# A change to a kernel

A Trainium2 kernel in raw Bass. Each change is traced through the code before it is run; then its result is given, and at the end why.

## The inputs

From the reference program:

~~~python
D_MODEL = 2048
BATCH = 1
SEQ = 256
DEPTH = 2
HEAD_DIM = 64
DIFF_HEADS = 8
DIFF_QK = 2 * DIFF_HEADS * HEAD_DIM
DIFF_V_DIM = 2 * HEAD_DIM
DIFF_V = DIFF_HEADS * DIFF_V_DIM
Q_BLOCK = 128
SWA_Q_HEADS = 16
SWA_KV_HEADS = 2
SWA_GROUP = SWA_Q_HEADS // SWA_KV_HEADS
SWA_WINDOW = 128
SWA_BLOCK = 128
SWA_Q = SWA_Q_HEADS * HEAD_DIM
SWA_KV = SWA_KV_HEADS * HEAD_DIM
EVEN_SPLITS = [DIFF_QK, DIFF_QK, DIFF_V, SWA_Q, SWA_KV, SWA_KV]
EVEN_IN = sum(EVEN_SPLITS)
MIX_WIDTH = DIFF_V + SWA_Q
LRU_WIDTH = D_MODEL
LRU_BLOCKS = 8
LRU_BLOCK_DIM = LRU_WIDTH // LRU_BLOCKS
CONV_WIDTH = 4
LRU_C = 8.0
D_FF = 4 * D_MODEL
N_EVEN = (DEPTH + 1) // 2
N_ODD = DEPTH // 2
EPS = 1e-6
DEPTH_2 = 1
ATTN_WIDTH = D_MODEL // 2
SSM_WIDTH = D_MODEL - ATTN_WIDTH
HEAD_DIM_2 = 128
N_HEADS = ATTN_WIDTH // HEAD_DIM_2
ROT_DIM = HEAD_DIM_2 // 4
ROPE_THETA = 500000.0
DILATED_PATTERNS = ((128, 1), (512, 4), (2048, 16))
ATT_BLOCK = 128
SSM_GROUP = 16
SSM_STATE = 64
DT_MIN = 1e-3
def setup_inputs(seed=0):
    out = dict(first_inputs(seed))
    for name, value in second_inputs(seed + 1).items():
        if name != "x":
            out[name + "_2"] = value
    return out
def setup_inputs(seed=0):
    import zlib
    import numpy as np
    out = dict(_drawn_inputs(seed))
    spreads = {}
    factors = {'even_sinks': 3.428,
     'odd_gate_b': 8.0,
     'norm1_g_2': 8.0,
     'a_re_2': 64.0,
     'a_im_2': 57.04,
     'log_dt_2': 64.0,
     'b_re_2': 64.0,
     'b_im_2': 64.0,
     'c_re_2': 64.0,
     'c_im_2': 64.0,
     'b_glu_2': 28.19,
     'norm2_g_2': 7.657,
     'final_g_2': 7.766}
    for name, (base, spread) in spreads.items():
        noise = np.random.default_rng([zlib.crc32(name.encode()), seed]).standard_normal(out[name].shape)
        drawn = base * np.exp(spread * noise) if base else spread * noise
        out[name] = __import__('jax').numpy.asarray(drawn.astype(out[name].dtype))
    for name, factor in factors.items():
        out[name] = (out[name] * factor).astype(out[name].dtype)
    return out
~~~

## The kernel

This version passes the check below. Parts that the changes do not touch are left out, as marked.

~~~python
from collections import namedtuple
from contextlib import ExitStack, contextmanager
import math
import numpy as np
import concourse.bass as bass
from concourse import mybir
F32 = mybir.dt.float32
F32R = mybir.dt.float32r
ALU = mybir.AluOpType
ACT = mybir.ActivationFunctionType
AX_X = mybir.AxisListType.X
P = 128
SEQ = 256
M = SEQ // P
D = 2048
KT = D // P
CH = 512
KU = 2
UNIT = KU * CH
NCH = D // CH
RAW_SLOTS, RING, AHEAD = 6, 5, 3
# ... lines 22 to 26 left out
HALF = SEQ // 2
# ... lines 28 to 32 left out
C_ARE, C_AIM, C_LDT = 256, 288, 320
# ... lines 34 to 37 left out
SEMAPHORES = {
# ... lines 39 to 54 left out
    "unit_used": "tensor: the products with a unit are done, its hi and lo slots are free",
    "half_used": "tensor: the products of a chunk's first token tile are done",
    "half_free_act": "scalar has read a chunk's first token tile out of PSUM",
    "half_free_dve": "vector has read a chunk's first token tile out of PSUM",
    "psum_free_act": "scalar has read a chunk out of its PSUM pair",
    "psum_free_dve": "vector has read a chunk out of its PSUM pair",
    "staged": "vector: a chunk is staged for its turn (squared, gelu or rotary applied)",
# ... lines 62 to 67 stand in the diff
    "rs_ready": "vector: its reciprocal, the stage's rms factors",
    "gain_loaded0": "an even chunk of a gain is on all partitions (16 a chunk)",
    "gain_loaded1": "the same for an odd chunk",
    "gain_used": "vector: it is multiplied in",
    "x_ready": "vector: a chunk of the residual stream (of a token tile, in a lead with a norm) is up to date",
# ... lines 73 to 166 left out
Pending = namedtuple("Pending", "kind ps to width")
class Tally:
    def __init__(self):
        self.n, self.turn, self.stride, self.evacuated_by = {}, None, {}, None
    def add(self, name, k=1):
        self.n[name] = self.n.get(name, 0) + k
        return self.at(name)
    def any(self, name, back=0):
        return self.n.get(name, 0) > back
    def at(self, name, back=0):
        value = self.n.get(name, 0) - back
        return value if self.turn is None or not self.stride.get(name) else self.turn * self.stride[name] + value
    @contextmanager
    def loop(self, turn, trips, **stride):
        before = dict(self.n)
        self.turn, self.stride = turn, stride
        yield
        self.turn, self.stride = None, {}
# ... lines 185 to 188 left out
def build(nc, i, out):
# ... lines 190 to 200 left out
    with ExitStack() as ctx:
        base = 18688
        K = 1024
        def at(name, offset, shape, dt=F32):
            return nc.alloc_sbuf_tensor_at(name, [P] + shape, dt, offset=base + int(offset * K))
# ... lines 206 to 212 stand in the diff
        col = at("col", 168, [3 * P])
# ... lines 214 to 251 left out
        pair = [ctx.enter_context(nc.psum_tensor(f"pair{k}", [P, M, CH], F32)) for k in range(2)]
        turn_ps = ctx.enter_context(nc.psum_tensor("turn_ps", [P, 4, SEQ], F32))
        misc_ps = ctx.enter_context(nc.psum_tensor("misc_ps", [P, 2, CH], F32))
        scratch_b = nc.dram_tensor("scratch_b", (8, P, 4 * P), F32).ap()
        scratch_c = nc.dram_tensor("scratch_c", (8, P, 5 * P), F32).ap()
        scratch_r = nc.dram_tensor("scratch_r", (8, P, 8 * HALF), F32).ap()
        sems = {name: ctx.enter_context(nc.semaphore(name)) for name in SEMAPHORES}
        SS, SSX, TOT, ROOT, RPOST, RS, LAM = 0, 8, 16, 18, 20, 22, 24
# ... lines 260 to 265 stand in the diff
        BU, Y_LAST, GLU, OUT_SSM, OUT_ATT = 13, 61, 64, 72, 88
        ITEMS = [(pr, m) for pr in range(4) for m in range(M)]
# ... lines 268 to 292 left out
        def batch_step(slot, after):
            for b, (_, end, _) in enumerate(BATCHES):
                k = 16 + 2 * end - 1
                if FIRST + 2 * k + (k >= 24) + 5 + after == slot:
                    return b
            return None
# ... lines 299 to 308 stand in the diff
                self.eng, self.T = eng, Tally()
            @contextmanager
            def loop(self, trips, **stride):
                with self.eng.Fori(0, trips) as turn:
                    with self.T.loop(turn, trips, **stride):
                        yield turn
            def nothing(self, *_, **__):
# ... lines 316 to 322 stand in the diff
                return 4 if prev.kind == "rope" or prev.kind == "gelu" == kind else min(3, units - 2)
            def lead_psum(self, k):
                if k % 3 == 0:
                    return [turn_ps[:, 2 * h].rearrange("p (k s) -> p k s", s=P) for h in range(2)]
                ps = (pair[1], misc_ps)[k % 3 - 1]
                return [ps[:, h, 0:SEQ].rearrange("p (k s) -> p k s", s=P) for h in range(2)]
            def late_psum(self, p, plain=False):
                if plain and p == 2:
                    return [turn_ps[:, 2 * h:2 * h + 2] for h in range(2)]
                ps = (pair[1], misc_ps, None, pair[1])[p] if plain else (pair[1], misc_ps)[p - 2]
                return [ps[:, h].rearrange("p (k s) -> p k s", s=SEQ) for h in range(2)]
            HALF = {"psum_free_act": "half_free_act", "psum_free_dve": "half_free_dve"}
# ... lines 335 to 337 left out
        class Sync(Program):
            def setup(self):
# ... lines 340 to 356 left out
                ):
                    sp.dma_start(dst, src).then_inc(sems["loaded"], 16)
# ... lines 359 to 373 left out
            def unit(self, src, width=CH):
                u = self.T.n.get("unit", 0)
                if self.T.turn is not None or u >= RAW_SLOTS:
                    self.eng.wait_ge(sems["lo_ready"], self.T.at("unit", RAW_SLOTS - 1))
                dst = raw[:, u % RAW_SLOTS].rearrange("p (t n) -> p t n", n=width)
                self.eng.dma_start(dst, src).then_inc(sems[f"raw{u % RAW_SLOTS}"], 16)
                self.T.add("unit")
            def chunk(self, kind, w, units=8, width=CH, lead=None, slot=None, prep=None, **_):
                src, t0, col0 = w
                if lead and lead.kind == "post":
                    self.T.add("x_ready", len(TILES))
                cols = slice(col0, col0 + width) if isinstance(col0, int) else bass.ds(col0, width)
                for j in range(units):
                    if self.preloaded:
                        self.preloaded -= 1
                        continue
                    each = UNIT // width
                    k = each * j
                    tiles = slice(t0 + k, t0 + k + each) if isinstance(t0, int) else bass.ds(t0 + k, each)
                    self.unit(src[:, tiles, cols], width)
                    if prep is not None:
                        self.prepare(prep, j)
                    if slot is not None:
                        self.mix_at(slot + j)
# ... lines 398 to 470 left out
            def final(self):
                for m in range(M):
                    for who, n in (("out_ready_act", 0), ("out_ready_dve", 3), ("out_ready_act", 1), ("out_ready_dve", 2)):
                        self.eng.wait_ge(sems[who], self.T.add(who))
                        cols = slice(n * CH, (n + 1) * CH)
                        self.eng.dma_start(out_v[:, m, cols], acc[:, m, cols]).then_inc(sems["stored"], 16)
                self.eng.wait_ge(sems["stored"], 16 * 4 * M)
        class Scalar(Program):
# ... lines 479 to 492 left out
            def conv(self):
# ... lines 494 to 498 left out
                if T.turn is not None or u >= RING:
                    self.eng.wait_ge(sems["unit_used"], T.at("unit", RING - 1))
                nc.scalar.activation(hi[:, r], raw[:, slot], ACT.Copy).then_inc(sems["hi_ready"], 1)
                T.add("unit")
            def evac(self, kind, ps, m, dst=None, width=CH):
# ... lines 504 to 508 left out
                if by == "psum_free_act":
                    if m == 0:
                        self.eng.wait_ge(sems["turned"], T.at("turned"))
                        if kind == "gelu":
                            self.eng.wait_ge(sems["staged"], T.at("staged"))
                        self.eng.wait_ge(sems["half_used"], T.at("half_used"))
# ... lines 515 to 520 stand in the diff
                        for c in range(2):
                            a = nc.scalar.activation(stg[:, m, P + 64 * c:P + 64 * c + 64],
# ... lines 523 to 529 stand in the diff
                if kind == "gelu":
                    self.eng.wait_ge(sems[by], T.at(by))
                    nc.scalar.activation(tmp[:], stg[:], ACT.Square).then_inc(sems["gelu_a"], 1)
                    T.add("gelu_a")
                if kind in ("relu2", "rope"):
                    T.add("staged")
            def gelu_finish(self):
                T = self.T
                self.eng.wait_ge(sems["gelu_b"], T.add("gelu_b"))
                nc.scalar.activation(tmp[:], tmp[:], ACT.Tanh, scale=GELU_3 / 2).then_inc(sems["gelu_a"], 1)
                T.add("gelu_a")
                T.add("staged")
            def square_sums(self, n):
                self.eng.wait_ge(sems["psum_free_dve"], self.T.at("psum_free_dve"))
# ... lines 544 to 549 left out
            def split(self, to):
                T = self.T
                T.add("turned")
                if to[0] == "conv":
                    self.eng.wait_ge(sems["turned"], T.at("turned"))
                    self.eng.wait_ge(sems["split_done"], T.at("split_done"))
# ... lines 556 to 562 left out
                elif to[0] in ("plain", "halves"):
                    self.eng.wait_ge(sems["turned"], T.at("turned"))
# ... lines 565 to 569 left out
                    a.then_inc(sems["split_done"], 1)
                elif to[0] is not None:
                    self.eng.wait_ge(sems["turned"], T.at("turned"))
                    nc.scalar.activation(to[0], turn_ps[:], ACT.Copy).then_inc(sems["split_hi"], 1)
                    T.add("split_hi")
                T.add("split_done")
            def split_conv(self, to):
                T, done = self.T, "conv_done" if to[0] == "conv" else "lru_z"
                self.eng.wait_ge(sems[done], T.add(done))
                nc.scalar.activation(ht_h[:, to[1]:to[1] + 4], conv_o[:], ACT.Copy, scale=1.0 if to[0] == "conv" else 0.5
                                     ).then_inc(sems["split_hi"], 1)
                T.add("split_hi")
            def chunk(self, kind, w, units=8, width=CH, prev=None, lead=None, to=None, dst=None, n=0, ss=True,
                      more=False, final=False, gate=None, lru=None, constant=False, slot=None, slot1=None, prep=None, bank=0,
                      stage=None, tail=False, parts=(), xlead=None, **_):
                T, ps = self.T, pair[bank]
                T.add("pe", units)
                if lead and lead.kind != "plain":
# ... lines 588 to 591 left out
                    self.evac(kind, ps, 0, dst, width)
                    self.conv()
# ... lines 594 to 600 stand in the diff
                            self.evac(kind, ps, 0, dst, width)
                        self.conv()
# ... lines 603 to 624 left out
                        if j == 3 and final and n < NCH - 1:
                            for k in ((0, 1) if n == 0 else (n + 1,)):
# ... lines 627 to 632 stand in the diff
                            self.gelu_finish()
                        if j == 2 and constant:
                            self.lru_constant()
                        if j in (1, 2) and gate is not None:
                            self.gate(gate, j - 1)
                        if j == 4 and lru is not None:
# ... lines 639 to 644 stand in the diff
                if tail:
                    nc.scalar.activation(unused, eps_col, ACT.Sqrt)
                    return
                if final:
# ... lines 649 to 656 stand in the diff
                if q % 2:
                    self.eng.wait_ge(sems["staged"], self.T.at("staged"))
                nc.scalar.dma_start(gains[q % 2], src.partition_broadcast(P)).then_inc(sems[f"gain_loaded{q % 2}"], 16)
            def lead(self, lead):
# ... lines 661 to 663 left out
                if lead.kind in ("first", "plain"):
                    self.root(D)
                    self.eng.wait_ge(sems["rs_ready"], self.T.add("rs_ready"))
            def post_lead(self, lead):
# ... lines 668 to 691 left out
                self.eng.wait_ge(sems["rs_ready"], T.add("rs_ready"))
            def out_square(self, m):
                T, free = self.T, ("half_free_dve", "psum_free_dve")[m]
                self.eng.wait_ge(sems[free], T.at(free))
# ... lines 696 to 707 left out
                self.eng.wait_ge(sems["psum_free_dve"], self.T.at("psum_free_dve"))
# ... lines 709 to 717 left out
                    self.eng.wait_ge(sems["turned"], T.add("turned"))
# ... lines 719 to 722 left out
                    a.then_inc(sems["split_hi"], 1)
# ... lines 724 to 733 left out
                    self.eng.wait_ge(sems["turned"], T.add("turned"))
# ... lines 735 to 738 left out
                    a.then_inc(sems["split_hi"], 1)
# ... lines 740 to 749 left out
                self.eng.wait_ge(sems["turned"], T.add("turned"))
# ... lines 751 to 758 left out
                    a.then_inc(sems["split_hi"], 1)
# ... lines 760 to 762 left out
                    self.eng.wait_ge(sems["psum_free_dve"], T.at("psum_free_dve", 3 - n))
# ... lines 764 to 784 left out
            def gate(self, c, g):
                T, ps = self.T, (pair[1], misc_ps)[g]
                self.eng.wait_ge(sems["unit_used"], self.gates_done - 1 + g)
# ... lines 788 to 871 left out
                self.eng.wait_ge(sems["unit_used"], self.T.at("pe"))
# ... lines 873 to 976 left out
                self.eng.wait_ge(sems["unit_used"], self.glu_base + 4 * half + 4)
# ... lines 978 to 1017 left out
                    self.eng.wait_ge(sems["rs_ready"], T.add("rs_ready"))
# ... lines 1019 to 1021 left out
        class Vector(Program):
# ... lines 1023 to 1037 left out
            def conv(self):
# ... lines 1039 to 1042 left out
                self.eng.wait_ge(sems["hi_ready"], T.at("unit", -1))
                nc.vector.tensor_tensor(lo[:, r], raw[:, slot], hi[:, r].bitcast(F32),
                                        ALU.subtract).then_inc(sems["lo_ready"], 1)
                T.add("unit")
            def evac(self, kind, ps, m, dst=None, width=CH, pe=None):
# ... lines 1048 to 1052 left out
                if by == "psum_free_act":
                    if m == 0:
                        return
                    if kind == "relu2":
                        self.eng.wait_ge(sems[by], T.at(by))
                        nc.vector.tensor_tensor(stg[:], stg[:], stg[:], ALU.mult).then_inc(sems["staged"], 1)
# ... lines 1059 to 1067 left out
                if m == 0:
                    if kind == "up":
                        self.eng.wait_ge(sems["psum_free_act"], T.at("psum_free_act"))
                    self.eng.wait_ge(sems["half_used"], T.at("half_used"))
                else:
# ... lines 1073 to 1078 stand in the diff
                    a = nc.vector.tensor_tensor(dst[:, m], ps[:, m], dst[:, m], ALU.add)
                a.then_inc(sems[by if m else self.HALF[by]], 1)
            def gelu_finish(self):
                T = self.T
                self.eng.wait_ge(sems["gelu_a"], T.add("gelu_a"))
                nc.vector.scalar_tensor_tensor(stg[:], tmp[:], 1.0, stg[:], ALU.add, ALU.mult).then_inc(sems["staged"], 1)
                T.add("staged")
            def rope(self):
# ... lines 1087 to 1093 left out
                ins.then_inc(sems["dve_step"], 1)
                self.eng.wait_ge(sems["dve_step"], self.T.add("dve_step"))
                nc.vector.tensor_tensor(x1, q[:, 0], q[:, 1], ALU.subtract)
                ins = nc.vector.tensor_tensor(x2, q[:, 2], q[:, 3], ALU.add)
                ins.then_inc(sems["staged"], 1)
                self.T.add("staged")
            def split(self, to):
# ... lines 1101 to 1104 left out
                if to[0] == "lru":
                    self.eng.wait_ge(sems["turned"], T.at("turned"))
# ... lines 1107 to 1115 left out
                if to[0] is None:
                    self.eng.wait_ge(sems["turned"], T.at("turned"))
                    a = nc.vector.tensor_copy(to[1], turn_ps[:, 0:to[1].shape[1]])
                else:
# ... lines 1120 to 1125 stand in the diff
                if j:
                    self.eng.wait_ge(sems["dve_step"], T.n["tap_at"])
# ... lines 1128 to 1135 left out
                    a.then_inc(sems["dve_step"], 1)
# ... lines 1137 to 1141 left out
            def split_conv(self, to):
                T, kind, t0 = self.T, *to
                self.eng.wait_ge(sems["split_hi"], T.add("split_hi"))
# ... lines 1145 to 1149 left out
                a.then_inc(sems["split_done"], 1)
            def chunk(self, kind, w, units=8, width=CH, prev=None, lead=None, to=None, dst=None, n=0, ss=True,
                      more=False, final=False, gate=None, lru=None, constant=False, slot=None, slot1=None, bank=0,
                      stage=None, tail=False, parts=(), xlead=None, **_):
                T, ps = self.T, pair[bank]
                T.add("pe", units)
                if lead and lead.kind != "plain":
# ... lines 1157 to 1160 left out
                    self.evac(kind, ps, 0, dst, width)
                    self.conv()
# ... lines 1163 to 1169 stand in the diff
                            if at_j == j and what == "split":
                                self.late_lo(xlead, p, True)
                        if lead and j == units - 3:
                            self.eng.wait_ge(sems["squared"], T.add("squared", 4))
                            self.norm_factor(SSX, RS, "rs_ready")
# ... lines 1175 to 1180 left out
                        if j == (0 if units == 4 else 3) and stage is not None and n:
# ... lines 1182 to 1187 stand in the diff
                            self.split_conv(prev.to)
# ... lines 1189 to 1194 left out
                        if j == 5 and lru is not None:
# ... lines 1196 to 1201 stand in the diff
                    return
# ... lines 1203 to 1209 stand in the diff
                self.lo_part(lead, 0)
# ... lines 1211 to 1219 left out
            def post_lead(self, lead):
# ... lines 1221 to 1249 left out
                halves = st(SSX, 8).rearrange("p (m n) -> p m n", m=M)[:, :, 0:2]
                nc.vector.tensor_reduce(st(TOT, M), halves, AX_X, ALU.add).then_inc(sems["tot_ready"], 1)
                T.add("tot_ready")
# ... lines 1253 to 1259 stand in the diff
                self.eng.wait_ge(sems["squared"], T.add("squared"))
# ... lines 1261 to 1265 left out
                nc.vector.reciprocal(st(RPOST + m), st(ROOT + m)).then_inc(sems["dve_step"], 1)
                self.eng.wait_ge(sems["dve_step"], T.add("dve_step"))
            def apply_gain(self, n):
                T, cols = self.T, slice(n * CH, (n + 1) * CH)
# ... lines 1270 to 1282 left out
            def tile_lo(self, lead, p, m):
                T, src, tok = self.T, self.lead_psum(TILES.index((p, m))), slice(m * P, (m + 1) * P)
                T.add("turned", 2)
                for h in range(2):
                    self.eng.wait_ge(sems["split_hi"], T.add("split_hi"))
# ... lines 1288 to 1292 left out
                    a.then_inc(sems["split_done"], 1)
# ... lines 1294 to 1305 left out
                    ins.then_inc(sems["dve_step"], 1)
                    self.eng.wait_ge(sems["dve_step"], T.add("dve_step"))
            def residual(self, p, m):
                T, cols = self.T, slice(p * CH, (p + 1) * CH)
# ... lines 1310 to 1319 left out
                    self.eng.wait_ge(sems["split_hi"], T.add("split_hi"))
# ... lines 1321 to 1325 left out
                    a.then_inc(sems["split_done"], 1)
# ... lines 1327 to 1332 left out
                    self.eng.wait_ge(sems["split_hi"], T.add("split_hi"))
# ... lines 1334 to 1342 left out
                    a.then_inc(sems["split_done"], 1)
# ... lines 1344 to 1348 left out
                nc.vector.tensor_scalar(z[2], lam, -1.0, None, ALU.mult).then_inc(sems["dve_step"], 1)
                self.eng.wait_ge(sems["dve_step"], T.add("dve_step"))
# ... lines 1351 to 1353 left out
                nc.vector.tensor_scalar(z[3], z[1], 2.0, None, ALU.add).then_inc(sems["dve_step"], 1)
                self.eng.wait_ge(sems["dve_step"], T.add("dve_step"))
                nc.vector.reciprocal(z[4], z[3]).then_inc(sems["dve_step"], 1)
                self.eng.wait_ge(sems["dve_step"], T.add("dve_step"))
                nc.vector.tensor_tensor(z[3], z[1], z[4], ALU.mult).then_inc(sems["dve_step"], 1)
                self.eng.wait_ge(sems["dve_step"], T.add("dve_step"))
                nc.vector.tensor_tensor(z[4], z[3], z[3], ALU.mult).then_inc(sems["dve_step"], 1)
                self.eng.wait_ge(sems["dve_step"], T.add("dve_step"))
                nc.vector.tensor_scalar(z[5], z[4], 1.0 / 17, None, ALU.mult).then_inc(sems["dve_step"], 1)
                self.eng.wait_ge(sems["dve_step"], T.add("dve_step"))
                for odd in (15, 13, 11, 9, 7, 5, 3):
                    ins = nc.vector.scalar_tensor_tensor(z[5], z[5], 1.0 / odd, z[4], ALU.add, ALU.mult)
                    ins.then_inc(sems["dve_step"], 1)
                    self.eng.wait_ge(sems["dve_step"], T.add("dve_step"))
                nc.vector.scalar_tensor_tensor(z[5], z[5], 1.0, z[3], ALU.add, ALU.mult).then_inc(sems["dve_step"], 1)
                self.eng.wait_ge(sems["dve_step"], T.add("dve_step"))
                nc.vector.tensor_scalar(z[6], lam, 0.0, 8.0, ALU.min, ALU.mult).then_inc(sems["dve_step"], 1)
                self.eng.wait_ge(sems["dve_step"], T.add("dve_step"))
# ... lines 1372 to 1400 left out
                                                   ).then_inc(sems["dve_step"], 1)
                    self.eng.wait_ge(sems["dve_step"], self.T.add("dve_step"))
# ... lines 1403 to 1422 left out
                a.then_inc(sems["dve_step"], 1)
                self.eng.wait_ge(sems["dve_step"], T.add("dve_step"))
                nc.vector.tensor_reduce(st(LAMS, 2), probs[:, 0, :, 0:64], AX_X, ALU.add).then_inc(sems["lam_dot"], 1)
                nc.vector.tensor_scalar(subg[:], subg[:], 1.0 - LAMBDA_INIT, None, ALU.mult)
                nc.vector.tensor_scalar(nsink, sink[:], -1.0, None, ALU.mult).then_inc(sems["dve_step"], 1)
                self.eng.wait_ge(sems["dve_step"], T.add("dve_step"))
# ... lines 1429 to 1438 left out
                    mk.unsqueeze(1).to_broadcast([P, 2, keys]), ALU.mult, ALU.add).then_inc(sems["dve_step"], 1)
                self.eng.wait_ge(sems["dve_step"], T.add("dve_step"))
                a = nc.vector.tensor_reduce(st(MAXN + q, 2), scores[:, b, :, 0:keys], AX_X, ALU.max, negate=True)
                if kind == "window":
                    a.then_inc(sems["dve_step"], 1)
                    self.eng.wait_ge(sems["dve_step"], T.add("dve_step"))
# ... lines 1445 to 1452 left out
                                            ALU.add).then_inc(sems["dve_step"], 1)
                    self.eng.wait_ge(sems["dve_step"], T.add("dve_step"))
# ... lines 1455 to 1457 left out
                    nc.vector.reciprocal(st(r, 2), st(SUMS + q, 2)).then_inc(sems["dve_step"], 1)
                    self.eng.wait_ge(sems["dve_step"], T.add("dve_step"))
                    nc.vector.tensor_scalar(pb, sc[:, 0], st(r), None, ALU.mult)
                    nc.vector.tensor_tensor(st(r + 1), st(r + 1), st(LAM), ALU.mult).then_inc(sems["dve_step"], 1)
                    self.eng.wait_ge(sems["dve_step"], T.add("dve_step"))
# ... lines 1463 to 1686 left out
            def gained(self, n):
                T, cols = self.T, slice(n * CH, (n + 1) * CH)
# ... lines 1689 to 1713 left out
        class Tensor(Program):
# ... lines 1715 to 1722 left out
            def unit(self, x, ps, t0, first, last, width, tokens=(0, 1)):
                T, each, (xh, xl) = self.T, UNIT // width, x
                r = T.n.get("unit", 0) % RING
                if 0 in tokens:
                    self.eng.wait_ge(sems["lo_ready"], T.at("unit", -1))
# ... lines 1728 to 1736 left out
                if 1 in tokens:
                    mm.then_inc(sems["unit_used"], 1)
# ... lines 1739 to 1741 left out
            def pair_free(self):
                T, last = self.T, self.last_by
                for name in ("psum_free_act", "psum_free_dve"):
                    if name == last:
                        self.eng.wait_ge(sems[self.HALF[name]], T.at(self.HALF[name]))
                    elif T.any(name):
                        self.eng.wait_ge(sems[name], T.at(name))
            def other_half_free(self):
                if self.last_by:
                    self.eng.wait_ge(sems[self.last_by], self.T.at(self.last_by))
            last_by = None
            def turn(self, prev):
                self.eng.wait_ge(sems[self.STAGED[prev.kind]], self.T.at(self.STAGED[prev.kind]))
                self.eng.wait_ge(sems["split_done"], self.T.at("split_done"))
                tiles = prev.to[2] if len(prev.to) > 2 else 4
                for k in range(tiles):
                    for m in range(M):
                        a = nc.tensor.transpose(turn_ps[:, k, m * P:(m + 1) * P], stg[:, m, k * P:(k + 1) * P],
                                                ident[:])
                a.then_inc(sems["turned"], 1)
                self.T.add("turned")
                self.T.add("split_done")
# ... lines 1764 to 1769 stand in the diff
                    self.pair_free()
                if prep == 8:
# ... lines 1772 to 1777 left out
                end = 4 if tail else 2
# ... lines 1779 to 1781 left out
                for group in groups:
                    whole = len(group) == 1
                    for m in range(1 if whole else M):
                        if m and 0 in group:
                            self.other_half_free()
# ... lines 1787 to 1793 stand in the diff
                                if (m, j) in ((0, 3), (1, 0)):
# ... lines 1795 to 1802 left out
                            self.unit(x, ps, self.tile(x_tiles, width, j), j == 0, j == units - 1, width,
# ... lines 1804 to 1829 left out
                self.last_by = self.BY[kind]
                T.add(self.last_by)
# ... lines 1832 to 1837 stand in the diff
            def turn_x(self, p):
# ... lines 1839 to 1841 left out
                self.eng.wait_ge(sems["psum_free_dve"], T.at("psum_free_dve"))
# ... lines 1843 to 1845 left out
                for h in range(2):
# ... lines 1847 to 1850 left out
                    a.then_inc(sems["turned"], 1)
                T.add("turned", 2)
                T.add("split_done", 2)
            def turn_late(self, p):
# ... lines 1855 to 1858 left out
                for h in range(2):
# ... lines 1860 to 1863 left out
                    a.then_inc(sems["turned"], 1)
# ... lines 1865 to 1923 left out
            def gates(self, c):
# ... lines 1925 to 1928 left out
                for g in range(2):
                    ps, r = (pair[1], misc_ps)[g], T.n["unit"] % RING
# ... lines 1931 to 1956 left out
            def head_scores(self, k):
# ... lines 1958 to 1963 left out
                for s in range(2):
                    half = slice(64 * s, 64 * s + 64)
# ... lines 1966 to 2125 left out
            def glu(self, prev):
                T = self.T
                for half in range(2):
# ... lines 2129 to 2133 left out
                    for kk in range(4):
# ... lines 2135 to 2139 left out
                        for e in range(4):
                            cols = slice(e * P, (e + 1) * P)
                            for k in range(KU):
                                t = KU * Y_ORDER[kk] + k
                                first, last = kk == 0 and k == 0 and e % 2 == 0, kk == 3 and k == KU - 1
# ... lines 2145 to 2157 left out
        class Pool(Program):
# ... lines 2159 to 2173 left out
            def s5_params(self, step):
# ... lines 2175 to 2183 left out
                are, aim = col[:, C_ARE:C_ARE + 32], col[:, C_AIM:C_AIM + 32]
# ... lines 2185 to 2256 left out
            def glu(self, prev):
# ... lines 2258 to 2264 stand in the diff
                    self.prepare(prep)
                if slot is not None:
                    for j in range(units):
                        self.mix_at(slot + j)
            def prepare(self, g):
# ... lines 2270 to 2310 left out
                nc.gpsimd.tensor_tensor(cb, cb, t2, ALU.subtract).then_inc(sems["c_scaled"], 1)
# ... lines 2312 to 2319 left out
        XT, HT = (xt_h, xt_l), (ht_h, ht_l)
        def acc_cols(n):
            return acc[:, :, n * CH:(n + 1) * CH]
        def x_cols(n):
            return xres[:, :, n * CH:(n + 1) * CH]
        def ht_part(j):
            return ht_h[:, 4 * j:4 * j + 4], ht_l[:, 4 * j:4 * j + 4]
# ... lines 2327 to 2338 stand in the diff
                    e.s5_params(1)
# ... lines 2340 to 2349 left out
        def swiglu_group(e, g, hidden, lead=None, last=False):
            prev = None
            for j in range(hidden):
                c = g * D + j * CH
                first = lead is not None and j == 0
# ... lines 2355 to 2468 left out
~~~

## The check

Each version is built for the chip and then run in the instruction-level simulator with its race detector on. The run must end, and the outputs must be finite and agree with the reference within bounds. A version can fail by a data race, a semaphore race, a deadlock, NaN or inf, wrong values, a read of memory that it has not written, or a refusal by the build. The simulator fills memory that was never written with NaN and refuses most reads of bytes that still belong to an earlier tile. The race detector takes semaphore waits and drains, with what follows from them, as order. Queue order serves between TensorE's matmuls and transposes, except in the row-tile case below; on another engine it does not order a compute instruction's write after an earlier compute instruction's read, whatever the distance. It also counts as data races, when nothing orders them, two engines on one PSUM bank and 32-partition quadrant, reads included; two matmuls from different row tiles of one tiling mode into one bank and quadrant; and two Pool instructions in which different Q7 cores both read or both write the same 16 partitions, the cores being counted from each operand's start partition. A wait on an engine's compute instruction covers its earlier compute instructions. Most reads of SBUF or PSUM bytes last written under another tensor's name are refused, padding included.

## Change 1, to the kernel above

~~~diff
--- before.py
+++ after.py
@@ -62,6 +62,8 @@
     "turned": "tensor: a staged chunk, or a part of x, is turned in PSUM",
     "split_hi": "scalar: the hi part of turned features is written",
     "split_done": "vector: their lo part too (or scalar: they are copied), the turned PSUM is free",
+    "flip_read": "scalar: the right halves of a chunk that comes out turned are in stg",
+    "summed": "vector: the two halves of a chunk that comes out turned are added up, its four banks are free",
     "squared": "scalar: sums of squares of a chunk, or of a token tile of it, are written, tmp is free",
     "tot_ready": "vector: the tokens' sums of squares are added up",
     "root_ready": "scalar: root of the mean square + eps",
@@ -206,7 +208,8 @@
         raw = at("raw", 0, [RAW_SLOTS, UNIT])
         hi = at("hi", 24, [RING, UNIT], F32R)
         lo = at("lo", 44, [RING, UNIT], F32R)
-        xt_h, xt_l = at("xt_h", 64, [KT, SEQ], F32R), at("xt_l", 80, [KT, SEQ], F32R)
+        xt_hl = at("xt_hl", 64, [2, KT, SEQ], F32R)
+        xt_h, xt_l = xt_hl[:, 0], xt_hl[:, 1]
         ht_h, ht_l = at("ht_h", 96, [KT, SEQ], F32R), at("ht_l", 112, [KT, SEQ], F32R)
         xres, acc = at("xres", 128, [M, D]), at("acc", 144, [M, D])
         stg, tmp = at("stg", 160, [M, CH]), at("tmp", 164, [M, CH])
@@ -260,6 +263,7 @@
         LAMS, MAXN, SUMS, RSUM, ESINK, SUB = 26, 32, 36, 40, 48, 64
         eps_col, nsink, unused = stat[:, 127:128], stat[:, 128:144], stat[:, 144:145]
         guard = stat[:, 145:146]
+        RS2 = 148
         def st(a, n=1):
             return stat[:, a:a + n]
         decay2 = stat[:, 160:160 + SSM_TILES]
@@ -299,10 +303,11 @@
         def roots(b):
             return stat[:, SUB:SUB + 16].rearrange("p (m h) -> p m h", m=M)[:, :, BATCHES[b][0]:BATCHES[b][1]]
         class Program:
+            BANKS = ((turn_ps[:].rearrange("p (a two) s -> p a (two s)", two=2), pair[0][:]), (pair[1][:], misc_ps[:]))
             TURNED = ("copy", "relu2", "gelu", "rope", "up", "kv")
             BY = {"kv": "psum_free_act", "copy": "psum_free_act", "relu2": "psum_free_act", "gelu": "psum_free_act",
                   "rope": "psum_free_act", "tokens": "psum_free_act", "silu": "psum_free_act",
-                  "up": "psum_free_dve", "add": "psum_free_dve", "set": "psum_free_dve", "into": "psum_free_dve"}
+                  "sum": "psum_free_dve", "first": "psum_free_dve", "up": "psum_free_dve", "add": "psum_free_dve", "set": "psum_free_dve", "into": "psum_free_dve"}
             STAGED = {"kv": "psum_free_act", "copy": "psum_free_act", "up": "psum_free_dve",
                       "relu2": "staged", "gelu": "staged", "rope": "staged"}
             def __init__(self, eng):
@@ -316,7 +321,7 @@
                 pass
             setup = chunk = gates = s5_params = glu = final = mix_at = heads_at = prepare = split_window = nothing
             def turn_slot(self, prev, units, kind):
-                if prev is None:
+                if prev is None or prev.kind == "flip":
                     return -1
                 if prev.to[0] == "conv":
                     return 2
@@ -515,6 +520,7 @@
                     else:
                         self.eng.wait_ge(sems["unit_used"], T.at("pe"))
                     func = {"relu2": ACT.Relu, "silu": ACT.Silu}.get(kind, ACT.Copy)
+                    scale = 1.0 if kind == "relu2" else st(RS + m)
                     if kind == "kv":
                         for c, to in ((0, stg[:, m, 0:P]), (P, v_swa[:, m])):
                             nc.scalar.activation(to, ps[:, m, c:c + P], ACT.Copy, scale=st(RS + m))
@@ -523,7 +529,7 @@
                                                      ps[:, m, 64 - 64 * c:128 - 64 * c], ACT.Copy, scale=st(RS + m))
                     else:
                         to = stg[:, m, 0:width] if dst is None else dst[:, m]
-                        a = nc.scalar.activation(to, ps[:, m, 0:width], func, scale=st(RS + m))
+                        a = nc.scalar.activation(to, ps[:, m, 0:width], func, scale=scale)
                     a.then_inc(sems[by if m else self.HALF[by]], 1)
                 if m == 0:
                     return
@@ -594,7 +600,7 @@
                 else:
                     at = self.turn_slot(prev, units, kind)
                     for j in range(units - AHEAD + 1 if tail else units):
-                        if j == units - 1:
+                        if j == units - 1 and kind != "flip":
                             if lead:
                                 self.root(D)
                                 self.eng.wait_ge(sems["rs_ready"], T.add("rs_ready"))
@@ -627,6 +633,10 @@
                                 self.load_gain(16 + k, i["final_g_2"][k * CH:(k + 1) * CH])
                         if j == at:
                             self.split(prev.to)
+                        if j == 0 and prev and prev.kind == "flip":
+                            self.flip_read(prev)
+                        if j == 3 and prev and prev.kind == "flip":
+                            self.flip_hi(prev)
                         if prev and (prev.to[0], j) in (("conv", at + 3), ("lru", at + 2)):
                             self.split_conv(prev.to)
                         if j == 0 and prev and prev.kind == "gelu":
@@ -639,6 +649,9 @@
                             self.lru_decay(lru)
                         if j == 6 and lru is not None:
                             self.lru_root(lru)
+                if kind == "flip":
+                    self.flip_pe = T.at("pe")
+                    return Pending(kind, None, to, n)
                 if tail:
                     self.evac(kind, ps, 0, dst, width)
                 self.evac(kind, ps, 1, dst, width)
@@ -649,8 +662,22 @@
                     return
                 if kind in self.TURNED:
                     return Pending(kind, ps, to, width)
-                if kind in ("add", "set") and ss:
+                if kind in ("add", "set", "sum", "first") and ss:
                     self.unsquared = n
+            def flip_read(self, prev):
+                T, halves = self.T, stg[:].rearrange("p m (f s) -> p m f s", s=SEQ)
+                self.eng.wait_ge(sems["unit_used"], self.flip_pe)
+                self.eng.wait_ge(sems["split_done"], T.at("split_done"))
+                for half, banks in enumerate(self.BANKS[prev.width % 2]):
+                    a = nc.scalar.activation(halves[:, half], banks[:, :, SEQ:2 * SEQ], ACT.Copy)
+                a.then_inc(sems["flip_read"], 1)
+            def flip_hi(self, prev):
+                T = self.T
+                self.eng.wait_ge(sems["staged"], T.add("staged"))
+                nc.scalar.activation(prev.to[0], stg[:].rearrange("p m (f s) -> p (m f) s", s=SEQ), ACT.Copy
+                                     ).then_inc(sems["split_hi"], 1)
+                T.add("split_hi")
+                T.add("split_done")
             def load_gain(self, q, src):
                 if q >= 2:
                     self.eng.wait_ge(sems["gain_used"], q - 1)
@@ -1073,6 +1100,10 @@
                     self.eng.wait_ge(sems["unit_used"], pe or T.at("pe"))
                 if kind == "up":
                     a = nc.vector.scalar_tensor_tensor(stg[:, m], ps[:, m], st(RS + m), stg[:, m], ALU.mult, ALU.mult)
+                elif kind == "first":
+                    a = nc.vector.tensor_scalar(dst[:, m], ps[:, m], st(RS2 + m), None, ALU.mult)
+                elif kind == "sum":
+                    a = nc.vector.scalar_tensor_tensor(dst[:, m], ps[:, m], st(RS2 + m), dst[:, m], ALU.mult, ALU.add)
                 elif kind == "set":
                     a = nc.vector.tensor_copy(dst[:, m], ps[:, m])
                 else:
@@ -1120,6 +1151,24 @@
                     self.eng.wait_ge(sems["split_hi"], T.add("split_hi"))
                     a = nc.vector.tensor_tensor(to[1], turn_ps[:], to[0].bitcast(F32), ALU.subtract)
                 a.then_inc(sems["split_done"], 1)
+                T.add("split_done")
+            def flip_sum(self, prev):
+                T, sums = self.T, stg[:].rearrange("p m (f s) -> p m f s", s=SEQ)
+                self.eng.wait_ge(sems["flip_read"], T.at("summed") + 1)
+                for half, banks in enumerate(self.BANKS[prev.width % 2]):
+                    a = nc.vector.tensor_tensor(sums[:, half], banks[:, :, 0:SEQ], sums[:, half], ALU.add)
+                a.then_inc(sems["summed"], 1)
+                T.add("summed")
+            def flip_square(self, prev):
+                T = self.T
+                self.eng.wait_ge(sems["summed"], T.at("summed"))
+                nc.vector.scalar_tensor_tensor(stg[:], stg[:], 0.0, stg[:], ALU.max, ALU.mult).then_inc(sems["staged"], 1)
+                T.add("staged")
+            def flip_lo(self, prev):
+                T = self.T
+                self.eng.wait_ge(sems["split_hi"], T.add("split_hi"))
+                nc.vector.tensor_tensor(prev.to[1], stg[:].rearrange("p m (f s) -> p (m f) s", s=SEQ),
+                                        prev.to[0].bitcast(F32), ALU.subtract).then_inc(sems["split_done"], 1)
                 T.add("split_done")
             def conv_tap(self, t0, j):
                 T = self.T
@@ -1163,7 +1212,7 @@
                 else:
                     at = self.turn_slot(prev, units, kind)
                     for j in range(units - AHEAD + 1 if tail else units):
-                        if j == units - 1:
+                        if j == units - 1 and kind != "flip":
                             self.evac(kind, ps, 0, dst, width)
                         self.conv()
                         for p, what, at_j in parts:
@@ -1182,6 +1231,8 @@
                             self.apply_gain(n - 1)
                         if j == at:
                             self.split(prev.to)
+                        if prev and prev.kind == "flip" and j in (1, 2, 4):
+                            {1: self.flip_sum, 2: self.flip_square, 4: self.flip_lo}[j](prev)
                         if prev and prev.to[0] == "conv" and j in (at + 1, at + 2):
                             self.conv_tap(prev.to[1], j - at)
                         if prev and (prev.to[0], j) in (("conv", at + 3), ("lru", at + 2)):
@@ -1196,6 +1247,8 @@
                             self.lru_ratio(lru)
                         if j == 7 and lru is not None:
                             self.lru_drive(lru)
+                if kind == "flip":
+                    return Pending(kind, None, to, n)
                 if tail:
                     self.evac(kind, ps, 0, dst, width)
                     self.unread = kind, ps, 1, dst, width, T.at("pe")
@@ -1203,7 +1256,7 @@
                 self.evac(kind, ps, 1, dst, width)
                 if kind in self.TURNED:
                     return Pending(kind, ps, to, width)
-                if kind in ("add", "set") and ss:
+                if kind in ("add", "set", "sum", "first") and ss:
                     T.add("squared")
             def lead(self, lead):
                 kind = lead.kind
@@ -1253,7 +1306,9 @@
                 self.conv()
                 self.eng.wait_ge(sems["root_ready"], T.add("root_ready"))
                 nc.vector.reciprocal(st(RS, M), st(ROOT, M)).then_inc(sems["rs_ready"], 1)
-                T.add("rs_ready")
+                self.eng.wait_ge(sems["rs_ready"], T.add("rs_ready"))
+                nc.vector.tensor_tensor(st(RS2, M), st(RS, M), st(RS, M), ALU.mult).then_inc(sems["dve_step"], 1)
+                self.eng.wait_ge(sems["dve_step"], T.add("dve_step"))
                 self.conv()
             def sum_squares(self, m):
                 T = self.T
@@ -1764,6 +1819,11 @@
             def chunk(self, kind, w, x=None, units=8, width=CH, prev=None, lead=None, to=None, n=0, x_tiles=None,
                       slot=None, slot1=None, prep=None, bank=0, ready=None, tail=False, final=False, parts=(), **_):
                 T, ps = self.T, pair[bank]
+                if kind == "flip":
+                    return self.flip_chunk(x, prev, to, n, units)
+                if prev and prev.kind == "flip":
+                    T.add("split_done")
+                    self.eng.wait_ge(sems["summed"], T.at("summed", 1))
                 if bank:
                     self.eng.wait_ge(sems["psum_free_act"], T.at("psum_free_act", 1))
                 else:
@@ -1787,7 +1847,7 @@
                         for j in group:
                             if j == at and m == 0:
                                 self.turn(prev)
-                            if j == units - end and m == 0 and prev and kind in ("add", "set", "into"):
+                            if j == units - end and m == 0 and prev and kind in ("add", "set", "into", "sum", "first"):
                                 self.eng.wait_ge(sems["split_done"], T.at("split_done"))
                             if post:
                                 self.tile_wait(lead, j, 1 if whole else m)
@@ -1832,6 +1892,40 @@
                 if kind in ("relu2", "gelu", "rope"):
                     T.add("staged")
                 return Pending(kind, ps, to, width) if kind in self.TURNED else None
+            def flip_chunk(self, x, prev, to, n, units):
+                T = self.T
+                if prev and prev.kind == "flip":
+                    T.add("split_done")
+                    self.eng.wait_ge(sems["summed"], T.at("summed", 1))
+                else:
+                    self.settled = T.at("split_done")
+                    self.eng.wait_ge(sems["summed"], T.at("summed"))
+                self.eng.wait_ge(sems["split_done"], self.settled)
+                at = self.turn_slot(prev, units, "flip")
+                for j in range(units):
+                    if j == at:
+                        self.turn(prev)
+                        self.settled = T.at("split_done")
+                    r = T.n["unit"] % RING
+                    self.eng.wait_ge(sems["lo_ready"], T.at("unit", -1))
+                    h, l = (w[:, r].rearrange("p (t n) -> p t n", t=KU) for w in (hi, lo))
+                    for k in range(KU):
+                        t, s, e = KU * j + k, j == 0 and k == 0, j == units - 1 and k == KU - 1
+                        for f in range(4):
+                            if s and f >= 2 and n % 2 == 0:
+                                self.own_half_free(f - 2)
+                            ps, cols = self.BANKS[n % 2][f // 2][:, f % 2], slice(f * P, (f + 1) * P)
+                            nc.tensor.matmul(ps, h[:, k, cols], xt_hl[:, :, t], start=s, stop=False)
+                            a = nc.tensor.matmul(ps[:, 0:SEQ], l[:, k, cols], x[0][:, t], start=False, stop=e)
+                    a.then_inc(sems["unit_used"], 1)
+                    T.add("unit")
+                T.add("summed")
+                T.add("staged")
+                return Pending("flip", None, to, n)
+            def own_half_free(self, m):
+                last = self.last_by
+                name = last if m else self.HALF[last]
+                self.eng.wait_ge(sems[name], self.T.at(name))
             def tile_wait(self, lead, j, m):
                 before = 2 * TILES.index((j // 2, m)) if j < 4 else LATE[j // 2]
                 self.eng.wait_ge(sems["split_done"], self.T.n["lead_base"] + before + j % 2 + 1)
@@ -2258,7 +2352,8 @@
                 self.T.add("psum_free_act", 2)
             def chunk(self, kind, w, lead=None, slot=None, prep=None, units=8, **_):
                 T = self.T
-                T.add(self.BY[kind])
+                if kind != "flip":
+                    T.add(self.BY[kind])
                 if lead and lead.kind == "post":
                     self.eng.wait_ge(sems["x_ready"], T.add("x_ready", len(TILES)))
                 if prep is not None and prep < 8:
@@ -2327,12 +2422,15 @@
         def mlp_group(e, w1, w2, g, lead=None, params=False, prep=False, stage=None):
             prev = None
             for j in range(4):
-                prev = e.chunk("relu2", (w1, 0, g * D + j * CH), x=XT, to=ht_part(j), prev=prev,
-                               lead=lead if j == 0 else None, prep=j if prep else None)
+                w, first = (w1, 0, g * D + j * CH), lead if j == 0 else None
+                if first or prep:
+                    prev = e.chunk("relu2", w, x=XT, to=ht_part(j), prev=prev, lead=first, prep=j if prep else None)
+                else:
+                    prev = e.chunk("flip", w, x=XT, to=ht_part(j), prev=prev, n=j)
                 if params and j == 0:
                     e.s5_params(0)
             for n in range(NCH):
-                e.chunk("set" if lead else "add", (w2, g * KT, n * CH), x=HT, dst=acc_cols(n), n=n,
+                e.chunk("first" if lead else "sum", (w2, g * KT, n * CH), x=HT, dst=acc_cols(n), n=n,
                         prev=prev if n == 0 else None, ss=stage is not None, more=n < NCH - 1, stage=stage,
                         tail=stage is not None and n == NCH - 1, prep=4 + n if prep else None)
                 if params and n == 1:
~~~

### Trace

1. Hunks in order.
- New semaphores `flip_read`, `summed`.
- `xt_hl` [2, KT, SEQ] at offset 64; `xt_h`, `xt_l` become its views.
- `RS2 = 148`, two `stat` columns.
- `BANKS`: set 0 is `turn_ps` (f = 0, 1) and `pair[0]` (f = 2, 3); set 1 is `pair[1]` and `misc_ps`. Kinds "sum", "first" join `BY`.
- `turn_slot` gives -1 after a flip.
- Scalar: relu2 scale 1.0; no evac in a flip; `flip_read` at j == 0 and `flip_hi` at j == 3 of the next chunk; `flip_pe`.
- Vector: evacs "first" and "sum" with `st(RS2 + m)`; `flip_sum`, `flip_square`, `flip_lo` at j = 1, 2, 4; `RS2` written in `post_lead`.
- Tensor: `flip_chunk`, `own_half_free`, a `summed` wait in `chunk`.
- Pool: no `BY` count for a flip.
- `mlp_group`: flip wherever neither `first` nor `prep` holds.

2. Space and operands. `xt_hl` is 2·16·256·4 = 32768 bytes, offsets 64 to 96 KiB, the range of the two old tensors; every writer now uses the new name. `stat` columns 148 and 149 lie between `guard` (145) and `decay2` (160). Each flip output `BANKS[n % 2][f // 2][:, f % 2]` is 512 fp32, one bank, and `xt_hl[:, :, t]` gives 2·256 = 512 moving columns. `start=s` falls on the first matmul of each of four separate banks. `flip_sum` has one PSUM input and one SBUF input, which fits the Trainium skill, "PSUM — Partial Sum Buffer": a VectorE instruction takes at most one tensor input from PSUM. `flip_square` reads SBUF only.

3. Values. The left half holds h·xh + l·xh, the right half h·xl. The `stg` view puts (half, f % 2) at index f, matching `cols`. `max(x, 0)·x` is relu squared. With scale 1.0 the missing factor is rs², constant per token, and it is applied at the evac of the second product, where tokens are on partitions. `RS2` is written in `post_lead` after `wait_ge(rs_ready)` and followed by a `dve_step` wait. Whether every MLP lead is "post" is decided in left-out lines.

4. Lead group: relu2, F1, F2, F3 (n = 1, 2, 3), then "first". `summed` starts at 0.
- F1 uses set 1. It waits `summed` ≥ 0 and `split_done` ≥ S, turns the relu2 chunk into `turn_ps` at `at`, and sets `settled` = S+1.
- F2 uses set 0. It counts S+2, waits `summed` ≥ 1 − 1 = 0 and `split_done` ≥ S+1, so the split has read `turn_ps` before F2 overwrites it. `own_half_free` orders `pair[0]` after the relu2 evac.
- F3 uses set 1 and waits `summed` ≥ 2 − 1 = 1, the `flip_sum` of F1. That follows `flip_read` of F1, so both readers of set 1 are finished.
- "first" n = 0 waits `summed` ≥ 2, the sum of F2, before writing `pair[0]`. At `units - end` it waits `split_done` ≥ S+4, the `flip_lo` of F3. Which ht tiles fall before that point is in left-out lines.
The bank hand-over holds on all four chunks.

5. Group without lead: F0 to F3. F0 waits `summed` ≥ 3, all earlier sums. `last_by` is "psum_free_dve", so `own_half_free(0)` and `(1)` wait on the last evac of `pair[0]`. F1 waits `summed` ≥ 3 again, which covers the former F3 in set 1. F2 waits for 4, F3 for 5. Other users of `pair[1]` and `misc_ps` before a flip sit in left-out lines.

6. Two engines on one bank? Scalar `flip_read` reads the right halves, Vector `flip_sum` the left halves of the same banks. `wait_ge(flip_read, T.at("summed") + 1)` separates them, and one `flip_read` increment comes per flip. Outside a loop the count is right; strides for loops are not printed.

7. `stg`, write after read. `flip_read` of F1 writes `stg` after `unit_used` ≥ `flip_pe`, which follows the turn that read `stg` on TensorE. For F2 it waits `split_done` ≥ S+2, the `flip_lo` of F1, which follows `split_hi` and so the `flip_hi` read. `flip_sum` waits `flip_read`, `flip_square` waits `summed`, `flip_hi` waits `staged`, `flip_lo` waits `split_hi`. Each link has a semaphore. A later relu2 evac into `stg` waits `half_used` of a later chunk, which follows TensorE's wait for S+4.

8. `ht` overwrite. `flip_hi` of F0 writes `ht_h[:, 0:4]`, read by the former group's second product. Those matmuls precede F0 on TensorE, and Scalar has waited `unit_used` ≥ `flip_pe`, which covers them.

9. Deadlock? `conv` runs AHEAD = 3 units before TensorE, so Scalar's step j of a chunk converts unit j+3 after `unit_used` for unit j−2. `flip_read` at step 0 needs all 8 units of the flip. Those were converted by step 4 of the flip. TensorE's entry waits (`summed` one back, `settled`, `own_half_free`) are met by work at steps 1 to 4 of the chunk before. `flip_hi` at 3 needs `flip_square` at 2, behind Vector's `conv` of units ≤ 5, which Scalar issues at step 2. `flip_lo` at 4 is needed by TensorE at unit 8 − `end` (6), and it depends on `unit_used` only up to unit 2. No cycle forms.

10. Tallies. Scalar adds "staged", "split_hi", "split_done" in `flip_hi`; Vector in `flip_square` and `flip_lo`; Tensor adds "staged" at the flip's end and "split_done" at the next chunk. One each per flip, so they agree. `half_used` and `BY` are skipped by all engines provided their adds are inside `evac` or after Tensor's early return, as the printed lines suggest for `T.add(self.last_by)`. Scalar adds "pe" for a flip before returning. `flip_chunk` adds "unit" but not "pe" on Tensor; no printed Tensor line reads "pe". Sync streams flip units unchanged.

11. Neighbours. `prev.to[0]` is an access pattern, compared with strings just as for relu2. Scalar's `lead` root at `units - 1` is skipped only in flips, which carry no lead. Scalar still waits for `unsquared` handling at left-out lines; "sum" and "first" take the same branches as "add" and "set" in every printed tuple. The write of `RS2` against earlier evac reads: Vector has waited on `root_ready`, downstream of Scalar's `psum_free_dve` waits. The two reads `flip_sum` issues back to back touch disjoint halves of `stg`.

12. Weighing. No printed line gives a fault certain on any schedule. The riskiest new access is F2's first matmul into `turn_ps`, closed by `self.eng.wait_ge(sems["split_done"], self.settled)`, and next F3's reuse of set 1, closed by `T.at("summed", 1)`. Open risks lie in unseen lines: loop strides for `summed`, kind tuples naming "add" or "set", a lead without `RS2`, and a refusal of the 512-column float32r operand. The version is expected to pass.

Verdict before the run: it passes the check (chance of passing: 62 in 100).

### Result

The version passed the check. It also gave the right result on a Trainium2 chip.

## Why change 1 passed

A near version read memory that it had not written, or went out of bounds:

~~~text
RuntimeError: Attempt to read data for sbuf tensor xt_hl_54 (id: 11) accessed memory that's potentially conflicting with
  - xt_h_52 (line 207, 
~~~

From that version to this one:

~~~diff
--- before.py
+++ after.py
@@ -209,6 +209,6 @@
         hi = at("hi", 24, [RING, UNIT], F32R)
         lo = at("lo", 44, [RING, UNIT], F32R)
-        xt_h, xt_l = at("xt_h", 64, [KT, SEQ], F32R), at("xt_l", 80, [KT, SEQ], F32R)
         xt_hl = at("xt_hl", 64, [2, KT, SEQ], F32R)
+        xt_h, xt_l = xt_hl[:, 0], xt_hl[:, 1]
         ht_h, ht_l = at("ht_h", 96, [KT, SEQ], F32R), at("ht_l", 112, [KT, SEQ], F32R)
         xres, acc = at("xres", 128, [M, D]), at("acc", 144, [M, D])
~~~

The easiest break was the new moving operand `xt_hl[:, :, t]` in `flip_chunk`, which reads hi and lo of one k-tile as 2·256 = 512 columns under a single tensor name. The deciding rule comes from the check and the message: most reads of bytes last written under another tensor's name are refused. The line `xt_h, xt_l = xt_hl[:, 0], xt_hl[:, 1]` makes both names views of `xt_hl`, so each write through them lands under the name that the matmul reads. The size is unchanged: 2·16·256·4 = 32768 bytes, offsets 64 to 96 K, ending where `ht_h` starts.

The near version kept `at("xt_h", 64, ...)` and `at("xt_l", 80, ...)` as tensors of their own and laid `xt_hl` over the same bytes. The writers filled `xt_h` and `xt_l`, and a read of `xt_hl` was refused: "read data for sbuf tensor xt_hl_54 ... potentially conflicting with xt_h_52". The message, which is printed cut short, names the tensors and no instruction; the reader is likely the first flip matmul, the one printed read of `xt_hl`. The kernel before the change had the same two allocations and no alias over them. The near version on a chip: not run.

In the lead group, F2's reuse of `turn_ps` and F3's reuse of set 1 hold through `wait_ge(sems["split_done"], self.settled)` and `T.at("summed", 1)`; versions without them: not run.

The trace in hindsight. The forecast was right. Step 2 decided it: "every writer now uses the new name" is the point that the near version broke, though step 12 did not rank it among the risks. Steps 4 to 7 closed the bank and `stg` hand-overs. One detail of step 9 is false: the `own_half_free` waits are not met by steps 1 to 4 of the chunk before. They are met by the evacs of the last chunk in `pair[0]`, which in the groups without lead stand at `units - 1` and after its loop. Those evacs need only products that TensorE issued before the flip, so step 9's conclusion that no cycle forms stands.

Steps 3, 4, 5, 6, 9, 10 and 11 rested partly on left-out lines (lead kinds, ht tiles before `units - end`, other users of set 1, strides, the order of `conv` waits, "pe" on Tensor, `root_ready`). The pass settles those doubts for this program, and shows that the build accepts the 512-column float32r operand.

To carry over. When a change adds an SBUF tensor over bytes that other names already cover so that one operand can span them, check that the old names become views of the new tensor, so that writers and the reader share one name.
